# A change to a kernel

A Trainium2 kernel in raw Bass. Each change is traced through the code before it is run; then its result is given, and at the end why.

## The inputs

From the reference program:

~~~python
D_MODEL = 1024
BATCH = 1
SEQ = 256
DEPTH = 2
DEC_BATCH = 8
DEC_SEQ = 4
PAST_LEN = 256
PAGE_SIZE = 128
HEAD_DIM = 64
H_A = 8
H_B = 8
KV_B = 2
G_B = H_B // KV_B
H_IDX = 8
D_IDX = 64
MOBA_BLOCK = 256
MOBA_TOPK = 3
DSA_TOPK = 256
NUM_BUCKETS = 32
MAX_DISTANCE = 128
D_CONV = D_MODEL
CONV_W = 3
N_GROUPS = 4
EXPERTS_PER_GROUP = 8
N_EXPERTS = N_GROUPS * EXPERTS_PER_GROUP
EXPERT_TOPK = 2
D_EXPERT = D_MODEL // 2
EXPERT_ROWS = 128
MOBA_Q_CHUNK = 32
DSA_Q_CHUNK = 128
LN_EPS = 1e-5
N_ATTN_LAYERS = (DEPTH + 1) // 2
N_CONV_LAYERS = DEPTH // 2
ATTN_COLS = (H_A * HEAD_DIM, H_A * HEAD_DIM, H_A * HEAD_DIM,
             H_B * HEAD_DIM, KV_B * HEAD_DIM, KV_B * HEAD_DIM,
             H_IDX * D_IDX, D_IDX, H_IDX)
ATTN_SPLITS = tuple(int(s) for s in np.cumsum(ATTN_COLS)[:-1])
ATTN_IN = sum(ATTN_COLS)
ATTN_OUT = (H_A + H_B) * HEAD_DIM
kernel_name = 'hybrid_moba_dsa_shortconv_hmoe_step'
F32 = jnp.float32
~~~

The reference program's inputs, by name, type and shape:

~~~text
x_prompt: float32 [1, 256, 1024]
x_sample: float32 [8, 4, 1024]
cache_k_a: float32 [1, 20, 128, 8, 64]
cache_v_a: float32 [1, 20, 128, 8, 64]
cache_k_b: float32 [1, 20, 128, 2, 64]
cache_v_b: float32 [1, 20, 128, 2, 64]
cache_k_idx: float32 [1, 20, 128, 64]
state_conv: float32 [1, 8, 2, 1024]
page_table: int32 [8, 2]
rel_bias: float32 [32, 16]
w_attn_in: float32 [1, 1024, 2888]
w_attn_out: float32 [1, 1024, 1024]
w_conv_in: float32 [1, 1024, 3072]
conv_w: float32 [1, 3, 1024]
w_conv_out: float32 [1, 1024, 1024]
w_router_group: float32 [2, 1024, 4]
b_router_group: float32 [2, 4]
w_router_expert: float32 [2, 1024, 32]
b_router_expert: float32 [2, 32]
w_exp_gate: float32 [2, 32, 1024, 512]
w_exp_up: float32 [2, 32, 1024, 512]
w_exp_down: float32 [2, 32, 512, 1024]
ln_g: float32 [2, 2, 1024]
ln_b: float32 [2, 2, 1024]
~~~

## The kernel

This version passes the check below. Parts that the changes do not touch are left out, as marked.

~~~python
import math
from contextlib import ExitStack
import numpy as np
import concourse.bass as bass
from concourse import mybir
F32 = mybir.dt.float32
I32 = mybir.dt.int32
U32 = mybir.dt.uint32
ALU = mybir.AluOpType
ACT = mybir.ActivationFunctionType
AX = mybir.AxisListType
D = 1024
DC = D // 128
SEQ = 256
DEC_B, DEC_T = 8, 4
NS = DEC_B * DEC_T
NTOK = SEQ + NS
TILES = [(0, 128), (128, 128), (256, NS)]
STEPS = (0, 2, 1)
DEPTH = 2
# ... lines 21 to 35 left out
NE, NG, EPG, FE = 32, 4, 8, 512
FC = FE // 128
CAP = 64
PASSES = -(-NTOK // CAP)
SLOTS = PASSES * NE * CAP
# ... lines 41 to 55 left out
def constants():
# ... lines 57 to 62 left out
    for g in range(2):
        tok = (4 * g + b) * DEC_T + q
        c[tok, C_REP + 128 * g + i] = 1.0
        c[i, C_PAT + 32 * g + tok] = 1.0
# ... lines 67 to 84 left out
def build_in(nc, t, ctx):
    def sem(name):
        return ctx.enter_context(nc.semaphore(name))
    TOTAL = 53200
    mem = ctx.enter_context(nc.sbuf_tensor("mem", [128, TOTAL], F32))
    def region(lo, hi):
        at = [lo]
        def take(*dims):
# ... lines 93 to 95 left out
            assert at[0] <= hi, (lo, hi, at[0])
            names = "abcd"[:len(dims)]
            if len(dims) > 1:
                sizes = {x: d for x, d in zip(names[:-1], dims)}
                a = a.rearrange("p (" + " ".join(names) + ") -> p " + " ".join(names), **sizes)
            return a
# ... lines 102 to 108 stand in the diff
    XT = common(DC, NTOK)
    LNP = common(2, D)
# ... lines 111 to 116 stand in the diff
    HOT, HOTK, LG, PEN, RANKT = common(3, NE), common(6, NE), common(NG + NE), common(NG), common(2, NE)
    STATS, MV, VE, RSTD = common(12), common(3, 2), common(3), common(3)
    XT_BANKS, LG_BANKS, RK_BANKS = (5, 6), (0, 4, 2), (7, 1, 3)
    ID, TRI, ONE = CST[:, C_ID:C_ID + 128], CST[:, C_TRI:C_TRI + 128], CST[:, C_ONE:C_ONE + 128]
    IOTA, IOTA_PAIR = CST[:, C_IOTA:C_IOTA + NE], CST[:, C_IOTA:C_IOTA + 2 * CAP]
# ... lines 122 to 124 left out
    WD = [s[:, 8192:12288].rearrange("p (c n) -> p c n", c=FC) for s in slots]
    slot0 = region(S0, S0 + SLOT)
    WOUT, V, KTOK = slot0(DC, D), slot0(3, 648), slot0(3, 704)
    att = region(S0 + SLOT, TOTAL)
    WIN = [att(DC, 512) for _ in range(3)]
    att_rest = region(S0 + 2 * SLOT, TOTAL)
    QKVT, BM = att_rest(19, NTOK), att_rest(17, 256)
# ... lines 132 to 134 left out
    KRAW = [sample(N_PAGES, 704) for _ in range(2)]
    KTB = [sample(6, NK_S) for _ in range(2)]
    over_bm = region(S0 + 2 * SLOT + 19 * NTOK, TOTAL)
    VRAW = [sample(N_PAGES, 640) for _ in range(2)] + [over_bm(N_PAGES, 640) for _ in range(4)] + [a[:, :, 0:640] for a in KRAW]
# ... lines 139 to 141 left out
    RIS = [sample(NK_S) for _ in range(2)]
    work = region(WORK, S0)
    PTB, SELM, ACC, RELU = work(2, 2, 128), work(2, 256), work(2, 256), work(4, 256)
    SBIAS, SMASK, PS4, SCS = work(2, NK_S), work(NK_S), work(4, NK_S), work(NK_S + PADS_S)
    AC = work(C_END - C_STAY)
    TAB, RB = work(TABLE_W), work(17)
    MX, SUM, RIN = work(32), work(32), work(32)
    SMX, SSUM, SRIN, MX8, WVT, WV, WM, PGT, PN = work(4), work(4), work(4), work(8), work(8), work(2), work(2, 32), work(16), work(4, 32)
# ... lines 150 to 156 stand in the diff
    WC = [slots[2 * (k // 3)][:, 4096 * (k % 3):4096 * (k % 3 + 1)].rearrange("p (c n) -> p c n", c=DC) for k in range(6)]
    WCO = region(S0 + SLOT, TOTAL)(DC, D)
    ULT = region(S0 + SLOT + 8192, TOTAL)(D)
    cv = region(WORK, S0)
    ZT, UB, HSB, CB = cv(DC, NTOK), cv(2, SEQ + 2 + DEC_B * 6), cv(2, NTOK), cv(2, NTOK)
    behind_yg = region(WORK + 4 * D, S0)
    SCW, SCT, UL = behind_yg(D), behind_yg(DC, 19), behind_yg(DC, 18)
    bank = [ctx.enter_context(nc.psum_tensor(f"bank{i}", [128, 512], F32)) for i in range(8)]
    table_d = nc.dram_tensor("bias_table", [128, 17, TABLE_W], F32).ap()
    xrows_d = [nc.dram_tensor(f"x_rows{i}", [NTOK, D], F32).ap() for i in range(DEPTH)]
    slot_tok_d = [nc.dram_tensor(f"slot_token{i}", [SLOTS, 1], I32).ap() for i in range(DEPTH)]
    yslot_d = [nc.dram_tensor(f"slot_out{i}", [NE * CAP, D], F32).ap() for i in range(DEPTH)]
    ymore_d = [nc.dram_tensor(f"slot_more{i}", [SLOTS - NE * CAP, D], F32).ap() for i in range(DEPTH)]
    ld_const, ld_x, ld_small, ld_rb, ld_ln, ld_pt, ld_wout = (sem("ld_" + n) for n in ("const", "x", "small", "rb", "ln", "pt", "wout"))
    ld_win = [sem(f"ld_win{k}") for k in range(3)]
    st_rows, st_out, st_tab, ld_bias, ld_state = (sem(n) for n in ("st_rows", "st_out", "st_tab", "ld_bias", "ld_state"))
    act_own, dve_own, pool_own = sem("act_own"), sem("dve_own"), sem("pool_own")
    rb_zero, rb_set, tab_psum, tab_sb = (sem(n) for n in ("rb_zero", "rb_set", "tab_psum", "tab_sb"))
    xT_psum, xT_evac, proj_psum, proj_evac = (sem(n) for n in ("xT_psum", "xT_evac", "proj_psum", "proj_evac"))
    ktok_psum, ktok_evac = sem("ktok_psum"), sem("ktok_evac")
    idx_psum, idx_relu, idx_acc, sel_ready, comb_ready = (sem(n) for n in ("idx_psum", "idx_relu", "idx_acc", "sel_ready", "comb_ready"))
    att_S, att_scored, att_exp, att_p, att_T, att_Tevac, att_O, att_Oevac = (
        sem("att_" + n) for n in ("S", "scored", "exp", "p", "T", "Tevac", "O", "Oevac"))
    ld_k = [sem(f"ld_k{k}") for k in range(3)]
    ld_v, ld_v_pool = sem("ld_v"), sem("ld_v_pool")
    kt_psum, kt_evac, k_new, q_zero, q_cut, smp_S, smp_Sevac, smp_relu = (
        sem(n) for n in ("kt_psum", "kt_evac", "k_new", "q_zero", "q_cut", "smp_S", "smp_Sevac", "smp_relu"))
    w_psum, w_mat, sc_psum, sc_mask, rep_psum = (sem(n) for n in ("w_psum", "w_mat", "sc_psum", "sc_mask", "rep_psum"))
    smp_scored, smp_exp, smp_p, smp_T, smp_Tevac, smp_O, smp_cut, smp_yT, smp_y = (
        sem("smp_" + n) for n in ("scored", "exp", "p", "T", "Tevac", "O", "cut", "yT", "y"))
    op_psum, ln_stat, ln_rstd, ln_done = (sem(n) for n in ("op_psum", "ln_stat", "ln_rstd", "ln_done"))
    ro_psum, ro_top, ro_exp, ro_hot, ro_rank, ro_slot = (sem("ro_" + n) for n in ("psum", "top", "exp", "hot", "rank", "slot"))
    st_x, zero_set, st_zero = (sem(n) for n in ("st_x", "zero_set", "st_zero"))
# ... lines 190 to 204 stand in the diff
            n[0] += 1
            ins.then_inc(own, 1)
            eng.wait_ge(own, n[0])
        return link
    def wait(eng, s, value):
        if isinstance(value, int) and value <= 0:
            return
        eng.wait_ge(s, value)
    def number(i, u):
        return 6 * i + u
    ORDER = [(2, 1, 0), (0, 2, 1)]
    def slot_of(layer, u):
        return ORDER[layer][u % 3]
    def slot_loads(layer, i, u):
        before = sum(1 for e in range(layer * NE) if slot_of(0, e) == slot_of(layer, u))
# ... lines 220 to 225 stand in the diff
    S_BANKS = (0, 1, 6, 7)
    pages = "l p t h d -> (l p) t (h d)"
    k_caches = [(t["cache_k_a"].rearrange(pages), 0, 512), (t["cache_k_b"].rearrange(pages), 512, 128),
                (t["cache_k_idx"].rearrange("l p t d -> (l p) t d"), 640, 64)]
    v_caches = [(t["cache_v_a"].rearrange(pages), 0, 512), (t["cache_v_b"].rearrange(pages), 512, 128)]
    n_phys = k_caches[0][0].shape[0]
    def load_batch(eng, b, caches, buf, done):
        for pg in range(N_PAGES):
            page = eng.value_load(PGT[0:1, b * N_PAGES + pg:b * N_PAGES + pg + 1].bitcast(I32), min_val=0, max_val=n_phys - 1)
            for cache, lo, n in caches:
                eng.dma_start(buf[:, pg, lo:lo + n], cache[page]).then_inc(done, 16)
# ... lines 237 to 241 left out
    def _(sp):
# ... lines 243 to 245 left out
        sp.dma_start(X[:, 0:2, :], t["x_prompt"][0].rearrange("(t p) d -> p t d", p=128)).then_inc(ld_x, 16)
        sp.dma_start(X[0:NS, 2, :], t["x_sample"].rearrange("b t d -> (b t) d")).then_inc(ld_x, 16)
        for k, (lo, n) in enumerate(W_BLOCKS):
            if k >= 3:
                sp.wait_ge(proj_psum, PROJ_END[k - 3])
            sp.dma_start(WIN[k % 3][:, :, 0:n], w_in[:, :, lo:lo + n]).then_inc(ld_win[k % 3], 16)
# ... lines 252 to 269 left out
        for b in range(DEC_B):
            wait(sp, kt_psum, 3 * (b - 2))
# ... lines 272 to 280 left out
        def load_expert(layer, i, u, free=None):
            e, k = number(i, u), slot_of(layer, u)
            if free is not None:
                wait(sp, gu_psum, free)
            sp.dma_start(WG[k], t["w_exp_gate"][layer, e].rearrange("(p c) f -> p c f", c=DC)).then_inc(ld_wg[k], 16)
            sp.dma_start(WU[k], t["w_exp_up"][layer, e].rearrange("(p c) f -> p c f", c=DC)).then_inc(ld_wu[k], 16)
            if free is not None:
                wait(sp, dn_psum, free)
            sp.dma_start(WD[k], t["w_exp_down"][layer, e].rearrange("(c p) n -> p c n", p=128)).then_inc(ld_wd[k], 16)
# ... lines 290 to 307 stand in the diff
                sp.wait_ge(dn_psum, base + NE)
                with sp.Fori(1, PASSES) as r:
                    with sp.Fori(0, NE) as e:
                        sp.wait_ge(s["dn"], (r - 1) * NE + e)
# ... lines 312 to 314 left out
                sp.wait_ge(s["dn"], n_more)
                sp.wait_ge(s["st"], 16 * n_more)
# ... lines 317 to 319 left out
        load_expert(0, 0, 0)
        sp.wait_ge(smp_y, 2)
        load_expert(0, 0, 1)
# ... lines 323 to 325 left out
        def load_conv(half, parts=range(3)):
            for part in parts:
                lo = part * D + half * 512
                sp.dma_start(WC[3 * half + part], w_cv[:, :, lo:lo + 512]).then_inc(ld_wc[half], 16)
        sp.wait_ge(gu_psum, NE - 2)
        sp.wait_ge(dn_psum, NE - 2)
# ... lines 332 to 336 left out
        sp.wait_ge(ln_done, 6)
# ... lines 338 to 340 left out
        load_expert(1, 0, 0)
        sp.wait_ge(cv_psum, 24)
        load_expert(1, 0, 1)
# ... lines 344 to 349 left out
        for j, i in enumerate(STEPS):
            lo, n = TILES[i]
            sp.wait_ge(ln_done, 9 + j + 1)
            out = t["y_prompt"][0, lo:lo + n] if n == 128 else t["y_sample"].rearrange("b t d -> (b t) d")
            sp.dma_start(out, X[0:n, i, :]).then_inc(st_out, 16)
        sp.wait_ge(st_out, 80)
    @block.gpsimd
    def _(pool):
        link = linker(pool, pool_own)
        nc.gpsimd.memset(ZERO.bitcast(I32), NTOK).then_inc(zero_set, 1)
# ... lines 360 to 365 stand in the diff
        for u in range(2 * HB):
            h, qt = HA + u // 2, u % 2
            n = 128 * (qt + 1)
            if u == 0:
                pool.wait_ge(ld_bias, 16 * 10)
            pool.wait_ge(sel_ready, qt + 1)
            wait(pool, att_scored, 2 * HA + u - 3)
            nc.gpsimd.tensor_tensor(COMB[:, u % 4, 0:n], BM[:, h, 256 - n:256] if qt == 0 else BM[:, h, 0:n],
                                    SELM[:, qt, 0:n], ALU.add).then_inc(comb_ready, 1)
        for b in range(DEC_B):
            lo = SEQ + DEC_T * b
            wait(pool, smp_S, b - 1)
            nc.gpsimd.tensor_copy(KTB[b % 2][:, 0:4, PAST:NK_S], QKVT[:, KA:KA + 4, lo:lo + DEC_T])
            nc.gpsimd.tensor_copy(KTB[b % 2][:, 4, PAST:NK_S], QKVT[:, KB, lo:lo + DEC_T])
            nc.gpsimd.tensor_copy(KTB[b % 2][0:64, 5, PAST:NK_S], QKVT[0:64, KI, lo:lo + DEC_T]).then_inc(k_new, 1)
# ... lines 381 to 385 left out
        def rstd(k):
            for j, i in enumerate(STEPS):
                n = TILES[i][1]
                pool.wait_ge(ln_stat, 3 * k + j + 1)
                nc.gpsimd.tensor_tensor(RSTD[0:n, i:i + 1], VE[0:n, i:i + 1], NEGH[0:n], ALU.pow).then_inc(ln_rstd, 1)
# ... lines 391 to 404 stand in the diff
                            out=slot_tok_d[layer], out_offset=bass.IndirectOffsetOnAxis(ap=SLOTI[0:n, 2 * i + k:2 * i + k + 1].bitcast(I32), axis=0),
                            in_=TOKI[0:n, i:i + 1].bitcast(I32), in_offset=None).then_inc(s["scat"], 16)
                pool.wait_ge(s["scat"], 96)
                with pool.Fori(1, PASSES) as r:
                    with pool.Fori(0, NE) as e:
                        n = (r - 1) * NE + e
                        pool.wait_ge(s["T"], n)
                        pool.dma_start(IDXC[0:CAP, 0:1].bitcast(I32), slot_tok_d[layer][bass.ds((r * NE + e) * CAP, CAP)]).then_inc(s["tok"], 16)
                        pool.wait_ge(s["tok"], 16 * (n + 1))
                        pool.sem_inc(pool_passed, 1)
                        pool.indirect_dma_start(
                            out=XG[0:CAP, :], out_offset=None, in_=xrows_d[layer],
                            in_offset=bass.IndirectOffsetOnAxis(ap=IDXC[0:CAP, 0:1].bitcast(I32), axis=0),
                            bounds_check=NTOK - 1, oob_is_err=False).then_inc(s["gath"], 16)
                pool.wait_ge(s["st"], 16 * n_more)
# ... lines 420 to 423 left out
            for j in range(6):
                i = STEPS[j // 2]
                n, col = TILES[i][1], 2 * i + j % 2
                if j >= 4:
                    pool.wait_ge(y_used, 6 * layer + j - 3)
                with pool.If(full > 0):
                    pool.indirect_dma_start(
                        out=YG[0:n, j % 4, :], out_offset=None, in_=ymore_d[layer],
                        in_offset=bass.IndirectOffsetOnAxis(ap=SLOTM[0:n, col:col + 1].bitcast(I32), axis=0),
                        bounds_check=SLOTS - NE * CAP - 1, oob_is_err=False).then_inc(s["more"], 16)
                    pool.wait_ge(s["more"], 16 * (j + 1))
                with pool.Else():
                    pool.nop()
                pool.indirect_dma_start(
                    out=YG[0:n, j % 4, :], out_offset=None, in_=yslot_d[layer],
                    in_offset=bass.IndirectOffsetOnAxis(ap=SLOTI[0:n, col:col + 1].bitcast(I32), axis=0),
                    bounds_check=NE * CAP - 1, oob_is_err=False).then_inc(ygath[j % 4], 16)
# ... lines 441 to 446 left out
    def _(act):
# ... lines 448 to 450 left out
        def silu(out, in_):
# ... lines 452 to 454 left out
        act.dma_start(PGT[0:1, :].bitcast(I32), t["page_table"].rearrange("(o b) n -> o (b n)", o=1)).then_inc(ld_pt, 16)
        for i in range(DEPTH):
# ... lines 457 to 460 left out
        def load_biases():
            act.wait_ge(st_tab, 16)
            def skew(offset, dims):
                return bass.AP(tensor=table_d.tensor, offset=offset, ap=dims)
# ... lines 465 to 471 left out
        def evac_xT(k, steps=range(3)):
            for j in steps:
                lo, n = TILES[STEPS[j]]
                for half in range(2):
                    act.wait_ge(xT_psum, 6 * k + 2 * j + half + 1)
                    copy(XT[:, 4 * half:4 * half + 4, lo:lo + n],
# ... lines 478 to 483 stand in the diff
                nc.scalar.activation(L8[0:n, 0:NG], L8[0:n, 0:NG], ACT.Exp, bias=GT[0:n, 0:1],
                                     accum_out=GSUM[0:n, i:i + 1]).then_inc(ro_exp, 1)
                act.wait_ge(ro_top, 2 * m + 2)
                nc.scalar.activation(RR[0:n, i:i + 1], TOP8[0:n, 1:2], ACT.Exp, bias=GT[0:n, 1:2]).then_inc(ro_exp, 1)
# ... lines 488 to 492 left out
        for g, (_, _, n, chunk, tile, col) in enumerate(PROJ):
# ... lines 494 to 501 left out
            elif chunk is None:
                rows = TILES[tile][1]
                copy(V[0:rows, tile, col:col + n], src[0:rows, 0:n]).then_inc(proj_evac, 1)
            elif chunk == KB:
                copy(QKVT[:, KB, :], src[:, 0:NTOK])
                copy(QKVT[0:64, KBS, :], src[64:128, 0:NTOK])
                copy(QKVT[64:128, KBS, :], src[0:64, 0:NTOK]).then_inc(proj_evac, 1)
            elif chunk == KI:
                copy(QKVT[0:64, KI, :], src[0:64, 0:NTOK])
                copy(QKVT[64:128, KI, :], src[0:64, 0:NTOK]).then_inc(proj_evac, 1)
            else:
                copy(QKVT[:, chunk, :], src[:, 0:NTOK]).then_inc(proj_evac, 1)
        for i in range(2 * HI):
            n = 128 * (i // HI + 1)
            act.wait_ge(idx_psum, i + 1)
            wait(act, idx_acc, i - 3)
# ... lines 518 to 523 left out
        def evac_T(u):
            act.wait_ge(att_T, u + 1)
            wait(act, att_O, u - 1)
# ... lines 527 to 536 left out
        for b in range(DEC_B):
            wait(act, smp_S, b - 1)
# ... lines 539 to 558 left out
        for mixer in range(2):
            act.wait_ge(smp_yT, mixer + 1)
            copy(YT[:, 4 * mixer:4 * mixer + 4, SEQ:NTOK],
                 bank[4 + mixer][:, 0:4 * NS].rearrange("p (c n) -> p c n", c=4)).then_inc(smp_y, 1)
        def experts(layer):
            base = NE * layer
            def store(row0, table, y, done):
                return act.dma_start(table[bass.ds(row0, CAP)].rearrange("j (h n) -> h j n", h=2),
                                     y).then_inc(done, 16)
            def gathered(i, v):
                Q = base // 2 + 3 * i + v
                act.wait_ge(xg_T, Q + 1)
                wait(act, gu_psum, 2 * Q - 4)
                for half in range(2):
                    last = copy(XGT[v][:, 4 * half:4 * half + 4, :],
                                bank[half][:, 0:8 * CAP].rearrange("p (c n) -> p c n", c=4))
                last.then_inc(xg_evac, 1)
            def output(i, u):
                E, k = base + number(i, u), u % 2
                act.wait_ge(dn_psum, E + 1)
                wait(act, st_y[k], store_count(layer, i, u) - 16)
                copy(YO[0:2 * CAP, k, :], bank[6 + k][0:2 * CAP, :]).then_inc(y_evac, 1)
                act.wait_ge(y_evac, E + 1)
                store(number(i, u) * CAP, yslot_d[layer], YO[0:2 * CAP, k, :], st_y[k])
            def step(i, u, before, nxt):
                E, k = base + number(i, u), u % 2
# ... lines 585 to 602 stand in the diff
            for k in range(2):
                act.wait_ge(st_y[k], 16 * (NE // 2) * (layer + 1))
            with act.If(full > 0):
                with act.Fori(1, PASSES) as r:
                    with act.Fori(0, NE) as e:
                        n = (r - 1) * NE + e
                        act.wait_ge(s["T"], n + 1)
                        copy(XGT[0][:, :, 0:CAP], bank[0][:, 0:DC * CAP].rearrange("p (c n) -> p c n", c=DC)).then_inc(s["Tevac"], 1)
                        act.wait_ge(s["gu"], n + 1)
                        silu(HID[CAP:2 * CAP, 0, :], bank[2][0:CAP, :]).then_inc(s["silu"], 1)
                        act.wait_ge(s["dn"], n + 1)
                        act.wait_ge(s["st"], 16 * n)
                        copy(YO[0:2 * CAP, 0, :], bank[6][0:2 * CAP, :]).then_inc(s["y"], 1)
                        act.wait_ge(s["y"], n + 1)
                        store(n * CAP, ymore_d[layer], YO[0:2 * CAP, 0, :], s["st"])
                act.wait_ge(s["st"], 16 * n_more)
            with act.Else():
                act.nop()
            for j, i in enumerate(STEPS):
                n = TILES[i][1]
# ... lines 623 to 632 left out
        for j in range(DC):
            k = j % 2
            act.wait_ge(cv_psum, 3 * j + 1)
            wait(act, cv_u, j - 1)
            copy(HSB[:, k, :], bank[3 * k][:, 0:NTOK]).then_inc(cv_h, 1)
        act.wait_ge(cv_lT, 1)
        copy(ULT[0:18, 0:512], bank[6][0:18, :])
        copy(ULT[0:18, 512:D], bank[7][0:18, :]).then_inc(cv_lsb, 1)
# ... lines 641 to 643 left out
    def _(dve):
        link = linker(dve, dve_own)
        V_ = nc.vector
# ... lines 647 to 649 left out
        for g in range(6):
# ... lines 651 to 653 left out
            lo, cols = (0, 512) if part == 0 else (512, 192)
            V_.tensor_copy(KTOK[0:n, i, lo:lo + cols], bank[g % 4][0:n, 0:cols]).then_inc(ktok_evac, 1)
        for i in range(2 * HI):
# ... lines 657 to 662 left out
            else:
                V_.scalar_tensor_tensor(acc, RELU[:, i % 4, 0:n], w, acc, ALU.mult, ALU.add).then_inc(idx_acc, 1)
# ... lines 665 to 679 left out
        def score(u):
# ... lines 681 to 683 left out
            wait(dve, att_T, u - NP + 1)
# ... lines 685 to 689 left out
            V_.tensor_tensor_reduce(PB[:, u % NP, 0:n], bank[S_BANKS[u % NSB]][:, 0:n], bias, -QK_SCALE, 3e38,
                                    ALU.add, ALU.min, MX[:, u:u + 1]).then_inc(att_scored, 1)
# ... lines 692 to 721 left out
        for g in range(2):
# ... lines 723 to 726 left out
            V_.tensor_tensor(PS4[:, 2 + g, :], bank[5][:, 0:NK_S], SBIAS[:, 1, :], ALU.add).then_inc(smp_Sevac, 1)
# ... lines 728 to 763 left out
        def norm_rows(k, j):
# ... lines 765 to 770 left out
            V_.tensor_scalar(VE[0:n, i:i + 1], MV[0:n, i, 1:2], EPS, None, ALU.add).then_inc(ln_stat, 1)
# ... lines 772 to 774 left out
            V_.scalar_tensor_tensor(x, x, RSTD[0:n, i:i + 1], LNP[0:n, 1, :], ALU.mult, ALU.add).then_inc(ln_done, 1)
        def mixed(layer, j):
# ... lines 777 to 779 left out
            parts = ([bank[2 * i + half][:, :] for half in range(2)] if n == 128
                     else [bank[4][NS * r:NS * r + NS, 0:D // 4] for r in range(4)])
            for r, y in enumerate(parts):
                w = D // len(parts)
                x = X[0:n, i, w * r:w * r + w]
                last = V_.scalar_tensor_tensor(x, x, ALPHA, y, ALU.mult, ALU.add)
            link(last)
            norm_rows(2 * layer, j)
        def choose(layer, j):
            i, m = STEPS[j], 3 * layer + j
            n = TILES[i][1]
# ... lines 791 to 793 left out
            link(V_.tensor_tensor(LG[0:n, :], bank[LG_BANKS[j]][0:n, 0:NG + NE], RBI[0:n, layer, :], ALU.add))
# ... lines 795 to 800 left out
            link(V_.tensor_scalar(PEN[0:n, :], PEN[0:n, :], -1.0, -NEG, ALU.add, ALU.mult))
            le = LG[0:n, NG:NG + NE]
            link(V_.tensor_tensor(le.rearrange("p (g e) -> p g e", g=NG), le.rearrange("p (g e) -> p g e", g=NG),
                                  PEN[0:n, :].unsqueeze(2).to_broadcast([n, NG, EPG]), ALU.add))
# ... lines 805 to 810 left out
            V_.tensor_tensor(HOT[0:n, i, :], HOTK[0:n, 2 * i, :], HOTK[0:n, 2 * i + 1, :], ALU.add).then_inc(ro_hot, 1)
        def rank(layer, j):
            i = STEPS[j]
            n = TILES[i][1]
# ... lines 815 to 817 left out
            link(V_.tensor_reduce(RK[0:n, 2 * i:2 * i + 2], RANKT[0:n], AX.X, ALU.add))
        def choose_rows(layer, i, v):
            q = 3 * i + v
            Q = NE // 2 * layer + q
            if not (isinstance(q, int) and q == 0):
# ... lines 823 to 829 stand in the diff
            dve.wait_ge(oh_half, Q + 1)
            for j, (_, n) in enumerate(TILES):
# ... lines 832 to 837 stand in the diff
            link(last)
            dve.wait_ge(ld_small, 8 * 16)
            mixed(layer, 0)
            mixed(layer, 1)
# ... lines 842 to 845 left out
            choose(layer, 2)
            rank(layer, 1)
            rank(layer, 2)
            link(V_.scalar_tensor_tensor(SLOTF, EF, float(CAP), RK, ALU.mult, ALU.add))
# ... lines 850 to 855 stand in the diff
            link(V_.scalar_tensor_tensor(SLOTF, QQ, float(NE * CAP - CAP), SLOTF, ALU.mult, ALU.add))
            V_.tensor_copy(SLOTI.bitcast(I32), SLOTF).then_inc(ro_slot, 1)
            link(V_.tensor_scalar(QQ, RK, float(CAP), -float(SLOTS + NE * CAP), ALU.is_lt, ALU.mult))
            link(V_.tensor_scalar(QQ, QQ, -1.0, -float(NE * CAP), ALU.mult, ALU.add))
            link(V_.tensor_tensor(SLOTF, SLOTF, QQ, ALU.add))
            V_.tensor_copy(SLOTM.bitcast(I32), SLOTF)
            link(V_.tensor_reduce(GT[0:1, 3:4], bank[RK_BANKS[2]][0:1, NE:2 * NE], AX.X, ALU.max))
            link(V_.tensor_scalar(GT[0:1, 4:5], GT[0:1, 3:4], float(CAP), None, ALU.is_gt))
            V_.tensor_copy(FLAG[0:1, layer:layer + 1].bitcast(I32), GT[0:1, 4:5]).then_inc(ro_slot, 1)
            dve.wait_ge(ro_exp, 6 * (layer + 1))
            for i, (_, n) in enumerate(TILES):
                link(V_.tensor_scalar(DEN[0:n, i:i + 1], RR[0:n, i:i + 1], 1.0, GSUM[0:n, i:i + 1], ALU.add, ALU.mult))
                link(V_.reciprocal(GATE[0:n, 2 * i:2 * i + 1], DEN[0:n, i:i + 1]))
# ... lines 869 to 893 stand in the diff
                with dve.Fori(1, PASSES) as r:
                    with dve.Fori(0, NE) as e:
                        n = (r - 1) * NE + e
                        dve.wait_ge(s["silu"], n + 1)
                        V_.tensor_tensor(HID[CAP:2 * CAP, 0, :], HID[CAP:2 * CAP, 0, :], bank[2][CAP:2 * CAP, :], ALU.mult).then_inc(s["h"], 1)
                        dve.wait_ge(s["hT"], n + 1)
                        V_.tensor_copy(HT[:, 0, :, :], bank[4][:, 0:FC * CAP].rearrange("p (f n) -> p f n", f=FC)).then_inc(s["hTe"], 1)
                dve.wait_ge(s["st"], 16 * n_more)
            with dve.Else():
                dve.nop()
            for j, i in enumerate(STEPS):
                n = TILES[i][1]
                x, y0, y1 = X[0:n, i, :], YG[0:n, 2 * j % 4, :], YG[0:n, 2 * j % 4 + 1, :]
# ... lines 907 to 909 left out
                V_.scalar_tensor_tensor(y1, y1, GATE[0:n, 2 * i + 1:2 * i + 2], y0, ALU.mult, ALU.add).then_inc(y_used, 1)
                dve.wait_ge(y_used, done + 1)
                V_.scalar_tensor_tensor(x, x, ALPHA, y1, ALU.mult, ALU.add).then_inc(y_used, 1)
# ... lines 913 to 919 left out
        for j in range(DC):
            k = j % 2
            up, us = UB[:, k, 0:SEQ + 2], UB[:, k, SEQ + 2:].rearrange("p (b w) -> p b w", b=DEC_B)
            cp, cs = CB[:, k, 0:SEQ], CB[:, k, SEQ:NTOK].rearrange("p (b q) -> p b q", b=DEC_B)
# ... lines 924 to 928 left out
            V_.tensor_tensor(us[:, :, 2:6], HSB[:, k, SEQ:NTOK].rearrange("p (b q) -> p b q", b=DEC_B),
                             gate_c[:, SEQ:NTOK].rearrange("p (b q) -> p b q", b=DEC_B), ALU.mult).then_inc(cv_u, 1)
# ... lines 931 to 939 left out
            V_.tensor_tensor(ZT[:, j, :], CB[:, k, :], bank[3 * k + 1][:, 0:NTOK], ALU.mult).then_inc(cv_z, 1)
# ... lines 941 to 943 left out
    def _(pe):
        mm = nc.tensor.matmul
        def tr(out, in_, n):
            return nc.tensor.transpose(out, in_, ID[0:n, 0:n] if n is not None else ID[CAP:2 * CAP, CAP:2 * CAP])
        pe.wait_ge(ld_const, 32)
        pe.wait_ge(ld_rb, 16)
        mm(bank[7][0:17, 0:TABLE_W], RB[0:33, :], OH[0:33, :], start=True, stop=True).then_inc(tab_psum, 1)
        def transpose_x(k, steps=range(3)):
            for j in steps:
                i = STEPS[j]
                n = TILES[i][1]
                for half in range(2):
                    m = 6 * k + 2 * j + half
                    wait(pe, xT_evac, m - 1)
# ... lines 958 to 964 left out
        for g, (load, lo, n, chunk, tile, _) in enumerate(PROJ):
            if g == 0 or PROJ[g - 1][0] != load:
                pe.wait_ge(ld_win[load % 3], 16 * (load // 3 + 1))
            wait(pe, proj_evac, g - 3)
            w = WIN[load % 3][:, :, lo:lo + n]
            out = bank[4 + g % 4]
            for c in range(DC):
# ... lines 972 to 975 left out
                elif chunk is None:
                    tok, rows = TILES[tile]
# ... lines 978 to 982 left out
        for g in range(6):
            (lo, n), part = TILES[g // 2], g % 2
            wait(pe, ktok_evac, g - 3)
# ... lines 986 to 994 left out
        for i in range(2 * HI):
            qt, h = i // HI, i % HI
            p, n = 64 * (h % 2), 128 * (qt + 1)
            wait(pe, idx_relu, i - 3)
# ... lines 999 to 1001 left out
        def scores(u):
# ... lines 1003 to 1009 left out
            wait(pe, att_scored, u - NSB + 1)
            mm(bank[S_BANKS[u % NSB]][:, 0:n], QKVT[p:p + 64, q, 128 * qt:128 * qt + 128], QKVT[p:p + 64, k, 0:n],
               start=True, stop=True).then_inc(att_S, 1)
        def transpose_p(u):
            pe.wait_ge(att_p, u + 1)
            wait(pe, att_Tevac, u - 1)
# ... lines 1016 to 1018 left out
        def values(u):
            h, qt = u // 2, u % 2
            pe.wait_ge(att_Tevac, u + 1)
            if u % 4 == 0:
                wait(pe, att_Oevac, u // 4 - 1)
# ... lines 1024 to 1037 left out
        def project_small(feat, w):
            lo = TILES[2][0]
# ... lines 1040 to 1044 left out
        def project(i, half, feat, w, chunks=range(DC)):
            lo, n = TILES[i]
# ... lines 1047 to 1056 left out
        def transpose_keys(b):
            pe.wait_ge(ld_k[b % 3], 16 * 3 * N_PAGES * (b // 3 + 1))
            for j in range(3):
                g = 3 * b + j
                wait(pe, kt_evac, g - 3)
# ... lines 1062 to 1070 left out
        for b in range(DEC_B):
# ... lines 1072 to 1078 left out
            rows = slice(32 * (b % 4), 32 * (b % 4) + 32)
# ... lines 1080 to 1082 left out
            mm(bank[6][rows, 0:NK_S], QIS[0:64, b, :], KTB[b % 2][0:64, 5, :], start=True, stop=True).then_inc(smp_S, 1)
# ... lines 1084 to 1088 left out
        def transpose_sample(j):
# ... lines 1090 to 1092 left out
            tr(bank[2 + j % 2][0:NS, 256:384], PN[:, j, :], 128).then_inc(smp_T, 1)
        def values_sample(mixer, g, lo, n):
            for kt in range(3):
                for r in range(4):
                    rows = slice(32 * r, 32 * r + 32)
# ... lines 1098 to 1119 left out
        for g in range(2):
            mm(bank[6 + g][:, 0:NK_S], REP[0:NS, 128 * g:128 * g + 128], SMASK[0:NS, :], start=True, stop=True).then_inc(rep_psum, 1)
# ... lines 1122 to 1130 left out
        def logits(layer, j):
            k, (lo, n) = 2 * layer + 1, TILES[STEPS[j]]
            pe.wait_ge(ln_done, 6 * layer + j + 1)
            transpose_x(k, [j])
            pe.wait_ge(xT_evac, 6 * k + 2 * j + 2)
            for c in range(DC):
                last = mm(bank[LG_BANKS[j]][0:n, 0:NG + NE], XT[:, c, lo:lo + n], WR[:, layer, c, :], start=c == 0, stop=c == DC - 1)
            last.then_inc(ro_psum, 1)
        def ranks(layer, j):
            pe.wait_ge(ro_hot, 3 * layer + j + 1)
            out, (_, n) = bank[RK_BANKS[j]], TILES[STEPS[j]]
            for q in range(j):
                rows = TILES[STEPS[q]][1]
                mm(out[0:n, 0:NE], ONE[0:rows, 0:n], HOT[0:rows, STEPS[q], :], start=q == 0, stop=False)
            last = mm(out[0:n, 0:NE], TRI[0:n, 0:n], HOT[0:n, STEPS[j], :], start=j == 0, stop=True)
            if j == 2:
                for q in range(3):
                    rows = TILES[STEPS[q]][1]
                    last = mm(out[0:1, NE:2 * NE], ONE[0:rows, 0:1], HOT[0:rows, STEPS[q], :], start=q == 0, stop=q == 2)
# ... lines 1150 to 1163 left out
            logits(layer, 2)
            ranks(layer, 1)
            ranks(layer, 2)
        def experts(layer):
# ... lines 1168 to 1179 stand in the diff
                    if c == 0 and up_ready is not None:
                        pe.wait_ge(*up_ready)
                    last = mm(out[CAP:2 * CAP, :], x[:, c, :], wu[:, c, :], start=c == 0, stop=c == DC - 1)
                return last
            def transpose_h(h, out):
                for f in range(FC):
                    last = tr(out[:, CAP * f:CAP * f + CAP], h[:, 128 * f:128 * f + 128], None)
                return last
            def down(h, wd, out):
                for f in range(FC):
                    for half in range(2):
# ... lines 1191 to 1232 stand in the diff
            pe.wait_ge(y_evac, base + NE)
            with pe.If(full > 0):
                with pe.Fori(1, PASSES) as r:
                    with pe.Fori(0, NE) as e:
                        n = (r - 1) * NE + e
                        pe.wait_ge(s["gath"], 16 * (n + 1))
                        pe.sem_inc(pe_passed, 1)
                        for c in range(DC):
                            last = tr(bank[0][:, CAP * c:CAP * c + CAP], chunk(XG[0:CAP, :], c), CAP)
                        last.then_inc(s["T"], 1)
                        pe.wait_ge(s["Tevac"], n + 1)
                        pe.wait_ge(s["w"], 48 * (n + 1))
                        gate_up(XGT[0][:, :, 0:CAP], WG[0], WU[0], bank[2]).then_inc(s["gu"], 1)
                        pe.wait_ge(s["h"], n + 1)
                        pe.sem_inc(pe_passed, 1)
                        transpose_h(HID[CAP:2 * CAP, 0, :], bank[4]).then_inc(s["hT"], 1)
                        pe.wait_ge(s["hTe"], n + 1)
                        pe.wait_ge(s["y"], n)
                        down(HT[:, 0, :, :], WD[0], bank[6]).then_inc(s["dn"], 1)
                pe.wait_ge(s["st"], 16 * n_more)
# ... lines 1253 to 1259 left out
        for c in range(DC):
            last = tr(bank[7][:, 19 * c:19 * c + 19], SCW[0:19, 128 * c:128 * c + 128], 19)
        last.then_inc(cv_in_T, 1)
        for j in range(3):
            pe.wait_ge(ln_done, 3 + j + 1)
            transpose_x(2, [j])
        pe.wait_ge(xT_evac, 18)
        for j in range(DC):
# ... lines 1268 to 1270 left out
            wait(pe, cv_z, j - 1)
# ... lines 1272 to 1310 left out
~~~

## The check

Each version is built for the chip and then run in the instruction-level simulator with its race detector on. The run must end, and the outputs must be finite and agree with the reference within bounds. A version can fail by a data race, a semaphore race, a deadlock, NaN or inf, wrong values, a read of memory that it has not written, or a refusal by the build. The simulator fills memory that was never written with NaN and refuses most reads of bytes that still belong to an earlier tile.

## Change 1, to the kernel above

~~~diff
--- before.py
+++ after.py
@@ -102,7 +102,7 @@
         return take
     SLOT = 3 * DC * FE
     S0 = TOTAL - 3 * SLOT
-    WORK = 9390
+    WORK = 9396
     common = region(0, WORK)
     CST = common(C_STAY)
     X = common(3, D)
@@ -111,6 +111,7 @@
     WR = common(DEPTH, DC, NG + NE)
     RBI = common(DEPTH, NG + NE)
     SLOTI, SLOTM, SLOTQ, TOKI, IDXC, FLAG = common(6), common(6), common(6), common(3), common(1), common(2)
+    TOKF, IDXG = common(3), common(2)
     ZERO = common(SLOTS // 128)
     NEGH, L8, GT, GATE, EF, RK, QQ, SLOTF = common(1), common(8), common(6), common(6), common(6), common(6), common(6), common(6)
     TOP8, GIX, EIX, GSUM, RR, DEN = common(8), common(8), common(8), common(3), common(3), common(3)
@@ -150,7 +151,9 @@
     REP, PAT, HM, NEW, OH = (AC[:, a - C_STAY:b - C_STAY] for a, b in (
         (C_REP, C_PAT), (C_PAT, C_HM), (C_HM, C_NEW), (C_NEW, C_OH), (C_OH, C_END)))
     moe = region(WORK, S0)
-    HID, HT, YO, OHP, XG = moe(2, FE), moe(2, FC, CAP), moe(2, D // 2), moe(3, 3, 2 * CAP), moe(D)
+    HID, HT, YO, OHP = moe(2, FE), moe(2, FC, CAP), moe(2, D // 2), moe(3, 3, 2 * CAP)
+    XROW = moe(2, D)
+    XG = XROW[:, 0, :]
     XT2 = XT.rearrange("p c n -> p (c n)")
     XGT = [a.rearrange("p (c n) -> p c n", c=DC) for a in (XT2[:, 0:DC * 2 * CAP], XT2[:, DC * 2 * CAP:2 * DC * 2 * CAP], moe(DC * 2 * CAP))]
     YG = region(WORK, S0)(4, D)
@@ -190,15 +193,16 @@
     ld_wg = [sem(f"ld_wg{k}") for k in range(3)]
     ld_wu = [sem(f"ld_wu{k}") for k in range(3)]
     ld_wd = [sem(f"ld_wd{k}") for k in range(3)]
-    oh_slot, oh_half, oh_ready, xg_T, xg_evac, gu_psum, silu_done, h_done, ht_T, ht_evac, dn_psum, y_evac = (
-        sem(n) for n in ("oh_slot", "oh_half", "oh_ready", "xg_T", "xg_evac", "gu_psum", "silu_done", "h_done", "ht_T", "ht_evac", "dn_psum", "y_evac"))
+    oh_slot, oh_half, oh_ready, ix_psum, ix_ready, xg_T, xg_evac, gu_psum, silu_done, h_done, ht_T, ht_evac, dn_psum, y_evac = (
+        sem(n) for n in ("oh_slot", "oh_half", "oh_ready", "ix_psum", "ix_ready", "xg_T", "xg_evac", "gu_psum", "silu_done", "h_done", "ht_T", "ht_evac", "dn_psum", "y_evac"))
+    xr_ld = [sem(f"xr_ld{k}") for k in range(2)]
     st_y = [sem(f"st_y{k}") for k in range(2)]
     ygath = [sem(f"ygath{k}") for k in range(4)]
     y_gated, y_used, pe_passed, pool_passed = sem("y_gated"), sem("y_used"), sem("pe_passed"), sem("pool_passed")
     ld_wc = [sem(f"ld_wc{k}") for k in range(2)]
     cv_in_T, cv_in, cv_psum, cv_h, cv_u, cv_z, cv_lT, cv_lsb = (
         sem("cv_" + n) for n in ("in_T", "in", "psum", "h", "u", "z", "lT", "lsb"))
-    more = [{n: sem(f"more{i}_{n}") for n in ("scat", "zero", "w", "tok", "gath", "T", "Tevac", "gu", "silu", "h", "hT", "hTe", "dn", "y", "st", "more")} for i in range(DEPTH)]
+    more = [{n: sem(f"more{i}_{n}") for n in ("scat", "w", "tok", "gath", "T", "Tevac", "gu", "silu", "h", "hT", "hTe", "dn", "y", "st", "more")} for i in range(DEPTH)]
     def linker(eng, own):
         n = [0]
         def link(ins):
@@ -220,6 +224,10 @@
         return 16 * (before + 2 * i + u // 3 + 1)
     def store_count(layer, i, u):
         return 16 * (layer * (NE // 2) + 3 * i + u // 2 + 1)
+    NOWHERE = 4096
+    NPAIR = NE // 2
+    def row_loads(layer, q):
+        return 16 * (layer * (NPAIR // 2) + q // 2 + 1)
     def ygath_count(layer, j):
         return 16 * (layer * (2 if j % 4 < 2 else 1) + j // 4 + 1)
     AHEAD, NP, NSB, SELECT = 2, 5, 4, 2
@@ -290,18 +298,10 @@
         def experts(layer):
             base = NE * layer
             load_expert(layer, 0, 2)
-            for j, i in enumerate(STEPS):
-                lo, n = TILES[i]
-                sp.wait_ge(ln_done, 6 * layer + j + 1)
-                sp.dma_start(xrows_d[layer][lo:lo + n], X[0:n, i, :]).then_inc(st_x, 16)
+            sp.wait_ge(ln_done, 6 * layer + 3)
             load_ln(2 * layer + 1)
-            for u in (3, 4, 5):
-                load_expert(layer, 0, u, base + u - 2)
-            with sp.Fori(1, NE // 6) as i:
-                for u in range(6):
-                    load_expert(layer, i, u, base + number(i, u) - 2)
-            for u in range(NE % 6):
-                load_expert(layer, NE // 6, u, base + number(NE // 6, u) - 2)
+            for e in range(3, NE):
+                load_expert(layer, e // 6, e % 6, base + e - 2)
             s = more[layer]
             full = sp.value_load(FLAG[0:1, layer:layer + 1].bitcast(I32), min_val=0, max_val=1)
             with sp.If(full > 0):
@@ -360,6 +360,8 @@
         nc.gpsimd.memset(NEGH, -0.5).then_inc(zero_set, 1)
         pool.wait_ge(zero_set, 2)
         nc.gpsimd.iota(TOKI.bitcast(I32), pattern=[[128, 3]], base=0, channel_multiplier=1).then_inc(zero_set, 1)
+        pool.wait_ge(zero_set, 3)
+        nc.gpsimd.tensor_scalar(TOKF, TOKI.bitcast(I32), float(-NOWHERE), None, ALU.add).then_inc(zero_set, 1)
         for layer in range(DEPTH):
             pool.dma_start(slot_tok_d[layer].rearrange("(p n) o -> p (n o)", p=128), ZERO.bitcast(I32)).then_inc(st_zero, 16)
         pool.wait_ge(proj_evac, len(PROJ))
@@ -391,14 +393,23 @@
         def experts(layer):
             base = NE * layer
             s = more[layer]
+            pool.wait_ge(ln_done, 6 * layer + 3)
+            nc.gpsimd.memset(XROW, 0.0).then_inc(zero_set, 1)
+            pool.wait_ge(zero_set, 5 + layer)
+            pool.wait_ge(st_x, 48 * (layer + 1))
+            for q in range(NPAIR):
+                Q = NPAIR * layer + q
+                pool.wait_ge(ix_ready, Q + 1)
+                wait(pool, xg_T, Q - 1)
+                pool.indirect_dma_start(
+                    out=XROW[:, q % 2, :], out_offset=None, in_=xrows_d[layer],
+                    in_offset=bass.IndirectOffsetOnAxis(ap=IDXG[:, q % 2:q % 2 + 1].bitcast(I32), axis=0),
+                    bounds_check=NTOK - 1, oob_is_err=False).then_inc(xr_ld[q % 2], 16)
+            pool.wait_ge(xg_T, NPAIR * (layer + 1))
             pool.wait_ge(ro_slot, 2 * layer + 2)
             full = pool.value_load(FLAG[0:1, layer:layer + 1].bitcast(I32), min_val=0, max_val=1)
             pool.wait_ge(st_zero, 16 * DEPTH)
-            pool.wait_ge(st_x, 48 * (layer + 1))
             with pool.If(full > 0):
-                nc.gpsimd.memset(XG, 0.0).then_inc(s["zero"], 1)
-                pool.wait_ge(s["zero"], 1)
-                pool.wait_ge(zero_set, 3)
                 for i, (_, n) in enumerate(TILES):
                     for k in range(2):
                         pool.indirect_dma_start(
@@ -478,6 +489,9 @@
                          bank[XT_BANKS[half]][:, :].rearrange("p (c n) -> p c n", c=4)[:, :, 0:n]).then_inc(xT_evac, 1)
         def route(layer):
             for j, i in enumerate(STEPS):
+                lo, rows = TILES[i]
+                act.wait_ge(ln_done, 6 * layer + j + 1)
+                act.dma_start(xrows_d[layer][lo:lo + rows], X[0:rows, i, :]).then_inc(st_x, 16)
                 evac_xT(2 * layer + 1, [j])
                 m, n = 3 * layer + j, TILES[i][1]
                 act.wait_ge(ro_top, 2 * m + 1)
@@ -585,18 +599,14 @@
                 act.wait_ge(gu_psum, E + 1)
                 wait(act, ht_T, E - 1)
                 silu(HID[CAP:2 * CAP, k, :], bank[2 + k][0:CAP, :]).then_inc(silu_done, 1)
+                if nxt is not None:
+                    gathered(*nxt)
                 if before is not None:
                     output(*before)
-                if nxt is not None:
-                    gathered(*nxt)
             gathered(0, 0)
-            for u in range(6):
-                step(0, u, (0, u - 1) if u else None, (0, u // 2 + 1) if u in (0, 2) else (1, 0) if u == 4 else None)
-            with act.Fori(1, NE // 6) as i:
-                for u in range(6):
-                    step(i, u, (i, u - 1) if u else (i - 1, 5), (i, u // 2 + 1) if u in (0, 2) else (i + 1, 0) if u == 4 else None)
-            for u in range(NE % 6):
-                step(NE // 6, u, (NE // 6, u - 1) if u else (NE // 6 - 1, 5), None)
+            for e in range(NE):
+                q = e // 2 + 1
+                step(e // 6, e % 6, ((e - 1) // 6, (e - 1) % 6) if e else None, (q // 3, q % 3) if e % 2 and q < NPAIR else None)
             output(NE // 6, NE % 6 - 1)
             s = more[layer]
             full = act.value_load(FLAG[0:1, layer:layer + 1].bitcast(I32), min_val=0, max_val=1)
@@ -823,7 +833,7 @@
                 dve.wait_ge(oh_ready, Q)
                 V_.tensor_scalar(SLOTQ, SLOTQ, float(-2 * CAP), None, ALU.add).then_inc(oh_slot, 1)
             dve.wait_ge(oh_slot, Q + 1)
-            wait(dve, xg_T, Q - 2)
+            wait(dve, ix_psum, Q - 2)
             for j, (_, n) in enumerate(TILES):
                 last = V_.tensor_scalar(OHP[0:n, v, j, :], IOTA_PAIR[0:n], SLOTQ[0:n, 2 * j:2 * j + 1], None, ALU.is_equal)
             last.then_inc(oh_half, 1)
@@ -832,6 +842,12 @@
                 last = V_.scalar_tensor_tensor(OHP[0:n, v, j, :], IOTA_PAIR[0:n], SLOTQ[0:n, 2 * j + 1:2 * j + 2], OHP[0:n, v, j, :],
                                                ALU.is_equal, ALU.add)
             last.then_inc(oh_ready, 1)
+        def find_rows(layer, q):
+            Q = NPAIR * layer + q
+            dve.wait_ge(ix_psum, Q + 1)
+            wait(dve, xr_ld[q % 2], row_loads(layer, q) - 16)
+            V_.tensor_scalar(IDXG[:, q % 2:q % 2 + 1].bitcast(I32), bank[q % 2][:, 0:1], float(NOWHERE), None,
+                             ALU.add).then_inc(ix_ready, 1)
         def route(layer):
             for buf, value in ((L8, NEG), (RK, 0.0), (EF, 0.0)):
                 last = V_.memset(buf, value)
@@ -850,6 +866,9 @@
             link(V_.tensor_scalar(QQ, RK, float(CAP), float(SLOTS), ALU.is_ge, ALU.mult))
             V_.tensor_tensor(SLOTQ, SLOTF, QQ, ALU.add).then_inc(oh_slot, 1)
             choose_rows(layer, 0, 0)
+            choose_rows(layer, 0, 1)
+            for q in range(2):
+                find_rows(layer, q)
             link(V_.memset(QQ, 0.0))
             for r in range(1, PASSES):
                 link(V_.scalar_tensor_tensor(QQ, RK, float(r * CAP), QQ, ALU.is_ge, ALU.add))
@@ -869,25 +888,21 @@
                 link(V_.tensor_tensor(GATE[0:n, 2 * i + 1:2 * i + 2], GATE[0:n, 2 * i:2 * i + 1], RR[0:n, i:i + 1], ALU.mult))
         def experts(layer):
             base = NE * layer
-            def hidden(i, u):
+            def hidden(i, u, q):
                 E, k = base + number(i, u), u % 2
                 dve.wait_ge(silu_done, E + 1)
                 h = HID[CAP:2 * CAP, k, :]
                 V_.tensor_tensor(h, h, bank[2 + k][CAP:2 * CAP, :], ALU.mult).then_inc(h_done, 1)
+                if q is not None:
+                    find_rows(layer, q)
                 dve.wait_ge(ht_T, E + 1)
                 wait(dve, dn_psum, E - 1)
                 V_.tensor_copy(HT[:, k, :, :], bank[4 + k][:, 0:FC * CAP].rearrange("p (f n) -> p f n", f=FC)).then_inc(ht_evac, 1)
-            def step(i, u, nxt):
-                if nxt is not None:
-                    choose_rows(layer, *nxt)
-                hidden(i, u)
-            for u in range(6):
-                step(0, u, (0, u // 2 + 1) if u in (0, 2) else (1, 0) if u == 4 else None)
-            with dve.Fori(1, NE // 6) as i:
-                for u in range(6):
-                    step(i, u, (i, u // 2 + 1) if u in (0, 2) else (i + 1, 0) if u == 4 else None)
-            for u in range(NE % 6):
-                step(NE // 6, u, None)
+            for e in range(NE):
+                q = e // 2 + 2 if e % 2 == 0 and e // 2 + 2 < NPAIR else None
+                if q is not None:
+                    choose_rows(layer, q // 3, q % 3)
+                hidden(e // 6, e % 6, q)
             s = more[layer]
             full = dve.value_load(FLAG[0:1, layer:layer + 1].bitcast(I32), min_val=0, max_val=1)
             with dve.If(full > 0):
@@ -1168,12 +1183,6 @@
             base = NE * layer
             def chunk(x, c):
                 return x.rearrange("n (p c) -> n p c", c=DC)[:, :, c]
-            def choose_tokens(v):
-                for c in range(DC):
-                    for j, (_, n) in enumerate(TILES):
-                        last = mm(bank[c // 4][:, 2 * CAP * (c % 4):2 * CAP * (c % 4 + 1)], chunk(X[0:n, j, :], c), OHP[0:n, v, j, :],
-                                  start=j == 0, stop=j == 2)
-                return last
             def gate_up(x, wg, wu, out, up_ready=None):
                 for c in range(DC):
                     mm(out[0:CAP, :], x[:, c, :], wg[:, c, :], start=c == 0, stop=c == DC - 1)
@@ -1191,42 +1200,52 @@
                         last = mm(out[CAP * half:CAP * half + CAP, :], h[:, f, :], wd[:, f, 512 * half:512 * half + 512],
                                   start=f == 0, stop=f == FC - 1)
                 return last
-            def gathered(i, v):
-                Q = base // 2 + 3 * i + v
+            def find_rows(q):
+                Q = NPAIR * layer + q
                 pe.wait_ge(oh_ready, Q + 1)
+                for j, (_, n) in enumerate(TILES):
+                    last = mm(bank[q % 2][:, 0:1], OHP[0:n, q % 3, j, :], TOKF[0:n, j:j + 1], start=j == 0, stop=j == 2)
+                last.then_inc(ix_psum, 1)
+            def gathered(q):
+                Q = NPAIR * layer + q
+                pe.wait_ge(xr_ld[q % 2], row_loads(layer, q))
                 wait(pe, xg_evac, Q)
-                choose_tokens(v).then_inc(xg_T, 1)
+                pe.wait_ge(ix_ready, min(Q + 2, NPAIR * (layer + 1)))
+                for c in range(DC):
+                    last = tr(bank[c // 4][:, 2 * CAP * (c % 4):2 * CAP * (c % 4 + 1)], chunk(XROW[:, q % 2, :], c), 2 * CAP)
+                last.then_inc(xg_T, 1)
             def output(i, u):
                 E, k, s = base + number(i, u), u % 2, slot_of(layer, u)
                 pe.wait_ge(ht_evac, E + 1)
                 wait(pe, y_evac, E - 1)
                 pe.wait_ge(ld_wd[s], slot_loads(layer, i, u))
                 down(HT[:, k, :, :], WD[s], bank[6 + k]).then_inc(dn_psum, 1)
-            def step(i, u, before, nxt):
+            def step(i, u, before):
+                e = number(i, u)
                 E, k, s, v = base + number(i, u), u % 2, slot_of(layer, u), u // 2
                 pe.wait_ge(xg_evac, base // 2 + 3 * i + v + 1)
                 wait(pe, h_done, E - 1)
                 pe.wait_ge(ld_wg[s], slot_loads(layer, i, u))
                 gate_up(XGT[v][:, :, CAP * k:CAP * k + CAP], WG[s], WU[s], bank[2 + k],
                         (ld_wu[s], slot_loads(layer, i, u))).then_inc(gu_psum, 1)
+                if e % 2 == 0 and e // 2 + 2 < NPAIR:
+                    find_rows(e // 2 + 2)
+                if e % 2 == 1 and e // 2 + 1 < NPAIR:
+                    gathered(e // 2 + 1)
                 if before is not None:
                     output(*before)
                 pe.wait_ge(h_done, E + 1)
                 wait(pe, ht_evac, E - 1)
                 pe.sem_inc(pe_passed, 1)
                 transpose_h(HID[CAP:2 * CAP, k, :], bank[4 + k]).then_inc(ht_T, 1)
-                if nxt is not None:
-                    gathered(*nxt)
-            gathered(0, 0)
-            step(0, 0, None, (0, 1))
+            pe.wait_ge(zero_set, 4)
+            for q in range(2):
+                find_rows(q)
+            gathered(0)
+            step(0, 0, None)
             output(0, 0)
-            for u in range(1, 6):
-                step(0, u, (0, u - 1) if u > 1 else None, (0, 2) if u == 2 else (1, 0) if u == 4 else None)
-            with pe.Fori(1, NE // 6) as i:
-                for u in range(6):
-                    step(i, u, (i, u - 1) if u else (i - 1, 5), (i, u // 2 + 1) if u in (0, 2) else (i + 1, 0) if u == 4 else None)
-            for u in range(NE % 6):
-                step(NE // 6, u, (NE // 6, u - 1) if u else (NE // 6 - 1, 5), None)
+            for e in range(1, NE):
+                step(e // 6, e % 6, ((e - 1) // 6, (e - 1) % 6) if e > 1 else None)
             output(NE // 6, NE % 6 - 1)
             s = more[layer]
             full = pe.value_load(FLAG[0:1, layer:layer + 1].bitcast(I32), min_val=0, max_val=1)
~~~

### Trace

1. Hunks in order.
- `WORK` goes 9390 to 9396; `TOKF` (3) and `IDXG` (2) join `common`.
- `moe`: `XG` becomes `XROW[:, 0, :]` of a two-buffer `XROW`.
- Semaphores `ix_psum`, `ix_ready`, `xr_ld[2]` arrive; `zero` leaves both `more` dicts. Helpers `NOWHERE`, `NPAIR`, `row_loads`.
- SP: the row stores leave; the expert loop is unrolled.
- Pool: `TOKF` is made; `XROW` is cleared; 16 indirect gathers per layer; the clear inside `If` leaves.
- ACT: stores `X` to `xrows_d`; `gathered` moves before `output`; unrolled.
- DVE: `OHP` reuse waits on `ix_psum`; `find_rows` reads `bank[q % 2]`, writes `IDXG`.
- PE: one-hot gather matmuls leave; `find_rows` matmuls and transposes of `XROW` use banks 0 and 1.

2. Space. `common` grows 6 words, and so does its limit. `S0 = 53200 - 36864 = 16336`, so `moe` has 6940 words. HID 1024, HT 512, YO 1024, OHP 1152, XROW 2048 and the third `XGT` 1024 make 6784 words, 27136 of 27760 bytes. `cv` takes 2304+612+576+576 = 4068, below the 4096 where `behind_yg` starts. The `work` total needs constants left out; it loses 6 words and cannot be formed. Semaphores grow by 4 - 2 = 2, and the names printed come to roughly 154 of the 256 on the core, of which some are reserved.

3. `TOKF`. Counts on `zero_set`: ZERO 1, NEGH 2, iota 3, then `pool.wait_ge(zero_set, 3)` and the add takes it to 4. `XROW` clears make 5 and 6, matching `5 + layer`. PE waits 4 before `find_rows`. All increments come from Pool, whose queue is FIFO by the skill's PSUM page. TOKF is fp32 from int32, both in SBUF, no PSUM operand: legal for Pool.

4. Index arithmetic. `mm(bank[q % 2][:, 0:1], OHP[0:n, q % 3, j, :], TOKF[0:n, j:j + 1], ...)` sums over tokens, giving tok - 4096 for a filled slot and 0 for an empty one; all 128 partitions are written. DVE adds 4096: tok, or 4096, which fails `bounds_check=NTOK - 1` (287) and is skipped. Could a slot name two tokens? Ranks give each assignment its own slot, and overflow has SLOTS = 10240 added, far outside 0..127 even after 15 subtractions of 128. Values are exact in fp32. An empty row keeps zero or an old finite row; the outputs of empty slots are not named by `SLOTI`.

5. Layout. `chunk(XROW, c)` is row n, column 8p+c; its transpose puts `[p, n]` in `bank[c // 4]` at 128*(c%4). ACT reads `"p (c n) -> p c n", c=4` with n = 128. The old matmul gave the same `[p, slot]`. Identity is `ID[0:128, 0:128]`. This agrees.

6. `OHP` reuse. For q=3, DVE waits `ix_psum >= Q - 2 = 1`: PE has finished pair 0 in the same third. Layer 1, Q=16, waits 14, but DVE itself waited for 16 in `find_rows(0, 15)`, so slot 0 is free. `oh_slot` gets one initial and 15 step increments per layer; Q=16 waits 17, which is 16+1.

7. `IDXG` and `XROW` reuse. DVE at q=2 waits `xr_ld[0] >= 16`, so gather 0 is finished before its index column is overwritten. Pool at q=2 waits `xg_T >= 1`, so the transposes of pair 0 are done. PE at q=15 waits `xr_ld[1] >= 16*8 = 128`, the eighth odd gather. Layer 1, q=0: 144 after 128 earlier. Each `xr_ld` has one DMA in flight, because the next waits for an `xg_T` that PE raises after its own wait; no partial count can be borrowed.

8. Banks 0 and 1. Could PE transposes overwrite a column DVE has not read? `gathered(0)` waits `ix_ready >= 2`, both first columns. At e=0 PE does `find_rows(2)` after gate_up(0), which waited `xg_evac >= 1`, so ACT has left the banks. At e=1 `gathered(1)` waits `ix_ready >= 3`: column 2 read. Middle, e=13: `gathered(7)` waits 9, with `find_rows(8)` issued at e=12. e=26 issues `find_rows(15)`; e=27 `gathered(14)` waits 16; e=29 `gathered(15)` waits min(17,16)=16. Each access by two engines is separated, which covers collision by bank.

9. First entry to those banks. `LG_BANKS[0]` is 0 and `RK_BANKS[1]` is 1. DVE reads both before `oh_ready` 1 and 2, which PE awaits. DVE still reads bank 3 (`RK_BANKS[2]`) later in `route`; expert 1's gate_up writes it only after step 0's `h_done >= 1`, raised after `route`. Safe.

10. Deadlock. DVE in `route` blocks in `find_rows` until PE does 0 and 1; PE needs `zero_set` 4, which Pool raises early, and `oh_ready` 1, 2, raised first. Pool gathers 0 and 1 on `ix_ready` 1, 2. Step 0: DVE raises h_done 1, then `find_rows(2)`, for which PE already issued its matmul before `h_done`. Step 1: PE gate_up, gathered(1), wait h_done 2; ACT silu(1), then gathered(1), then output(0). PE step 2 needs `xg_evac >= 2`, given before any wait of ACT on `dn_psum`. PE output(e-1) needs outputs through e-3 evacuated, done in ACT's step e-2. Last: e=31 gives ACT q=16, so None. No cycle.

11. `X` stores. ACT waits `ln_done` 6*layer+j+1, stores, and `st_x` gains 48 per layer; Pool waits 48*(layer+1), the full count. Can DVE's combine overwrite `X` under the store? It follows `ygath`, which Pool issues after that wait. SP kept `ln_done` before `load_ln`.

12. `XROW` aliases. The clear at `ln_done >= 3` follows all attention projections, which use up the `work` data. In layer 1 it waits 9, after every conv projection, so ZT and CB are dead. `UL` lies at 5272..5416 from WORK, inside `XROW[:, 1]`; PE's read of it stands in left-out lines, so its place relative to the projections is not visible. `SCW` (4096..5120) is loaded from left-out lines on ACT's queue after `experts(0)`, so after `dn_psum >= NE`; that count comes from output(31), after gathered(15) in PE order. YG reaches 4096 and overlaps `XROW[:, 0]`; Pool waits `xg_T` 16*(layer+1) first.

13. Overflow path. `XG` was cleared; now it holds finite bytes, gathered over by valid indices. `pool.wait_ge(xg_T, NPAIR * (layer + 1))` precedes it. The removed `zero` waits guarded only that clear.

14. Unrolled loops. SP's e=3 waits 1, as `base + u - 2` did; `slot_loads` takes the same i and u. XGT[0] for q=3 waits `gu_psum >= 2`.

15. Weighing. No fault follows from the printed lines. The riskiest new access is DVE's read of `bank[q % 2][:, 0:1]` beside PE's transposes; `pe.wait_ge(ix_ready, min(Q + 2, ...))` closes it. The residue is the unseen UL read. Forecast: it passes.

Verdict before the run: it passes the check (chance of passing: 83 in 100).

### Result

The version passed the check. It also gave the right result on a Trainium2 chip.

## Why change 1 passed

A near version failed with a data race:

~~~text
PsumBankConflict: PSUM bank conflict (core 0): PE WRITE(bank4) and the earlier DVE READ(bank4) both use PSUM bank 4, partitions 0-31, and nothing orders them: the earlier instruction is DVE instruction #373 and engine PE is only synchronized with DVE instructions through #372.
Prior Instruction I-3753 : DVE TensorScalarPtr wait:S[ix_psum]>=1 out=[dt.int32@mem_set+8614:[[53200, 128], [1, 1]]] in=[dt.float32@bank4_set+256:[[512, 128], [1, 1]], 4096] op0=AluOpType.add reverse0=False op1=AluOpType.bypass reverse1=False apply_transpose=False is_tensor_scalar_addr=False is_scalar_tensor_tensor=False is_tensor_tensor_scan=False negate_second_output=False  update:S[ix_ready]++1
[cut]
~~~

From that version to this one:

~~~diff
--- before.py
+++ after.py
@@ -227,5 +227,4 @@
     NOWHERE = 4096
     NPAIR = NE // 2
-    IX_AT = FC * CAP
     def row_loads(layer, q):
         return 16 * (layer * (NPAIR // 2) + q // 2 + 1)
@@ -848,5 +847,5 @@
             dve.wait_ge(ix_psum, Q + 1)
             wait(dve, xr_ld[q % 2], row_loads(layer, q) - 16)
-            V_.tensor_scalar(IDXG[:, q % 2:q % 2 + 1].bitcast(I32), bank[4][:, IX_AT + q:IX_AT + q + 1], float(NOWHERE), None,
+            V_.tensor_scalar(IDXG[:, q % 2:q % 2 + 1].bitcast(I32), bank[q % 2][:, 0:1], float(NOWHERE), None,
                              ALU.add).then_inc(ix_ready, 1)
         def route(layer):
@@ -1206,5 +1205,5 @@
                 pe.wait_ge(oh_ready, Q + 1)
                 for j, (_, n) in enumerate(TILES):
-                    last = mm(bank[4][:, IX_AT + q:IX_AT + q + 1], OHP[0:n, q % 3, j, :], TOKF[0:n, j:j + 1], start=j == 0, stop=j == 2)
+                    last = mm(bank[q % 2][:, 0:1], OHP[0:n, q % 3, j, :], TOKF[0:n, j:j + 1], start=j == 0, stop=j == 2)
                 last.then_inc(ix_psum, 1)
             def gathered(q):
@@ -1212,4 +1211,5 @@
                 pe.wait_ge(xr_ld[q % 2], row_loads(layer, q))
                 wait(pe, xg_evac, Q)
+                pe.wait_ge(ix_ready, min(Q + 2, NPAIR * (layer + 1)))
                 for c in range(DC):
                     last = tr(bank[c // 4][:, 2 * CAP * (c % 4):2 * CAP * (c % 4 + 1)], chunk(XROW[:, q % 2, :], c), 2 * CAP)
~~~

The change could most easily break where PE writes a second index column while DVE reads the first. In `route`, DVE issues both `choose_rows` calls before `find_rows(layer, 0)`, so `oh_ready` 2 releases PE's `find_rows(1)` before the column 0 read is done.

The near version put all columns in `bank[4]`. Its message names the DVE read with `wait:S[ix_psum]>=1` at bank 4, offset 256, and says PE is synchronized only through DVE #372, one before the read #373. PE's write is not named, but the DVE instruction issued just before that read is the one that raises `oh_ready` 2, so the write is the `find_rows(1)` matmul into the next column. The rule is bank by quadrant, not column: the message names bank 4, partitions 0-31, and the Trainium skill's PSUM page says the same of two engines.

Here `bank[q % 2][:, 0:1]` sends column 1 to bank 1 while DVE reads bank 0. Banks 0 and 1 also take PE's transposes, so `pe.wait_ge(ix_ready, min(Q + 2, NPAIR * (layer + 1)))` holds those until the columns are read. `find_rows(2)` returns to bank 0 only after `gathered(0)` waited `ix_ready` 2 and `gate_up` of expert 0 waited `xg_evac` 1. Dropping only that wait: not run.

The trace in hindsight. The forecast was right. Step 8 decided it: it followed the shared banks and the `ix_ready` counts 2, 3, 9, 16, 16, all of which recount. Its "Each access by two engines is separated" is true, but the pair that failed in the near version, `find_rows(1)` against DVE's read of column 0, was never tested there; nor was the bank alternation credited. Step 15 named the transposes as the risk and only the wait as the guard.

False number, step 2: "roughly 154" is the count before the change; the printed semaphores now number 156. Step 12 rested on left-out lines for the `UL` read and the `SCW` load; the pass shows no race there in the simulator, and the chip run gave the right result.

To carry over. When small PSUM results are produced by one engine ahead of another's reads, check each producer write against the reads still open in the same bank and quadrant, including back-to-back first trips, because disjoint columns do not separate them.
